# A change to a kernel

A Trainium2 kernel in raw Bass. Each change is traced through the code before it is run; then its result is given, and at the end why.

## The inputs

From the reference program:

~~~python
D_MODEL = 1024
BATCH = 1
SEQ = 512
DEPTH = 2
GRID_W = 64
CTX_LEN = 256
HEAD_DIM = 64
NA_HEADS = 6
NA_DIM = NA_HEADS * HEAD_DIM
NA_ROWS = 8
NA_COLS = 16
NA_QBLOCK = 16
NA_KSPAN = 32
HG_HEADS = 6
HG_DK = 64
HG_DV = 64
HG_DIM = HG_HEADS * HG_DV
HG_CHUNK = 64
CONV_DIM = 256
CONV_WIDTH = 3
MIX_DIM = NA_DIM + HG_DIM + CONV_DIM
N_EXPERTS = 16
EXPERT_DIM = 512
EC_CAPACITY_FACTOR = 2
ROPE_BASE = 10000.0
NORM_EPS = 1e-6
N_MOD = 6
N_A_LAYERS = DEPTH // 2
N_B_LAYERS = DEPTH - N_A_LAYERS
A_HEADS = D_MODEL // (2 * HEAD_DIM)
A_VDIM = 2 * HEAD_DIM
A_QK_WIDTH = A_HEADS * 2 * HEAD_DIM
A_V_WIDTH = A_HEADS * A_VDIM
B_HEADS = D_MODEL // HEAD_DIM
B_WIDTH = B_HEADS * HEAD_DIM
FFN_HIDDEN = 256 * ((8 * D_MODEL // 3 + 255) // 256)
BLOCK_Q = 128
NUM_BUCKETS = 32
MAX_DISTANCE = 128
N_MOD_2 = 9
EPS = 1e-6
_drawn_inputs = setup_inputs
def setup_inputs(seed=0):
    out = dict(first_inputs(seed))
    for name, value in second_inputs(seed + 1).items():
        if name != "x":
            out[name + "_2"] = value
    return out
def setup_inputs(seed=0):
    import zlib
    import numpy as np
    out = dict(_drawn_inputs(seed))
    spreads = {}
    factors = {'na_q_norm': 8.0,
     'na_k_norm': 8.0,
     'na_rpb': 6.395,
     'hg_norm': 3.269,
     'norm_g_2': 7.381,
     'a_lambda_2': 37.638,
     'a_subln_g_2': 25.517,
     'kv_ada_b_2': 7.976,
     'kv_norm_g_2': 8.0,
     'final_g_2': 8.079}
    for name, (base, spread) in spreads.items():
        noise = np.random.default_rng([zlib.crc32(name.encode()), seed]).standard_normal(out[name].shape)
        drawn = base * np.exp(spread * noise) if base else spread * noise
        out[name] = jnp.asarray(drawn.astype(out[name].dtype))
    for name, factor in factors.items():
        out[name] = (out[name] * factor).astype(out[name].dtype)
    return out
~~~

## The kernel

This version passes the check below. Parts that the changes do not touch are left out, as marked.

~~~python
from contextlib import ExitStack
import numpy as np
import concourse.bass as bass
from concourse import mybir
F32 = mybir.dt.float32
I32 = mybir.dt.int32
U32 = mybir.dt.uint32
F32R = mybir.dt.float32r
ALU = mybir.AluOpType
ACT = mybir.ActivationFunctionType
AX = mybir.AxisListType.X
P = 128
D = 1024
KT = D // P
NLAT, NCTX = 512, 256
# ... lines 16 to 20 left out
GRID_W, NA_ROWS, NA_COLS = 64, 8, 16
# ... lines 22 to 31 left out
FT = FFN // P
FT_TILES = -(-FT // KT)
A_HEADS, B_HEADS = 8, 16
# ... lines 35 to 38 left out
TILE = KT * P
# ... lines 40 to 60 left out
PCOL, N_PARAM = param_columns()
# ... lines 62 to 95 left out
def bias_tables(rpb):
# ... lines 97 to 99 left out
    for j, tiles in ((0, (3, 0)), (1, (0, 1)), (3, (2, 3))):
        qc = BLOCK * j + p % BLOCK
        first = np.clip(qc - NA_COLS // 2, 0, GRID_W - NA_COLS)
# ... lines 103 to 135 left out
FIRST = {}
_g = 0
for _name, _count in PLAN:
    FIRST[_name] = _g
# ... lines 140 to 144 left out
class Signal:
    def __init__(self, ctx, nc, name):
        self.sem = ctx.enter_context(nc.semaphore(name))
        self.count = 0
    def reserve(self, n):
        base = self.count
        self.count += n
        return base
def build(nc, wtile, wahead, wmod, wshift, conds, params, consts, rope, onehot, biases, x_in, out, dbg=None, dbg_name="X", upto=99, limit=10 ** 9):
    with ExitStack() as ctx:
        def sb(name, n):
            return ctx.enter_context(nc.sbuf_tensor(name, [P, n], F32))
# ... lines 157 to 160 left out
        X = sb_split("X", KT * NTOK)
        H = sb_split("H", 8192)
        ring = sb_split("ring", SLOTS * TILE)
        PB = sb_split("PB", 23552)
# ... lines 165 to 175 left out
        rb = spare[:, 0:NTOK]
        X_R, H_R, ring_R, PB_R, small_R, spare_R = (nc.alloc_sbuf_tensor_at(f"{name}_r", [P, n], F32R, offset=byte) for name, (byte, n) in (*((x, at_byte[x]) for x in ("X", "H", "ring", "PB", "small", "spare")),))
# ... lines 178 to 181 left out
        x_save = nc.dram_tensor("x_save", (P, KT * NTOK), F32, kind="Internal").ap()
# ... lines 183 to 186 left out
        frow_save = nc.dram_tensor("frow_save", (1, B_HEADS * NLAT), F32, kind="Internal").ap()
        sig = lambda name: Signal(ctx, nc, name)
# ... lines 189 to 229 left out
        tile_normed, tile_high = sig("tile_normed"), sig("tile_high")
        square_ready, square_added, squares_summed = sig("square_ready"), sig("square_added"), sig("squares_summed")
        norm_ready, root_ready = sig("norm_ready"), sig("root_ready")
        kv_saved, kv_loaded = sig("kv_saved"), sig("kv_loaded")
        rel_in, rel_ready, rel_saved, rel_loaded = sig("rel_in"), sig("rel_ready"), sig("rel_saved"), sig("rel_loaded")
        rel_spread, input_added = sig("rel_spread"), sig("input_added")
# ... lines 236 to 242 stand in the diff
        prod_ready, hid_split = sig("prod_ready"), sig("hid_split")
        gate_log, gate_low, gate_key, gate_sig = sig("gate_log"), sig("gate_low"), sig("gate_key"), sig("gate_sig")
        gate_full, scan_ready = sig("gate_full"), sig("scan_ready")
        between_copied, between_cleared = sig("between_copied"), sig("between_cleared")
# ... lines 247 to 252 left out
        pr = lambda name, i=0, n=1: par[:, PCOL[name] + i:PCOL[name] + i + n]
# ... lines 254 to 259 left out
        mcol = lambda which, i: mods[cur[0]][:, 72 * which + i:72 * which + i + 1]
# ... lines 261 to 266 left out
        COND_FFN = Xv[:, 0:4, NLAT:NTOK]
        MOD_FFN = [quarters(spare[:, 0:TILE]), quarters(spare[:, TILE:2 * TILE]), Xv[:, 4:8, NLAT:NTOK]]
# ... lines 269 to 298 left out
        def _(sp):
# ... lines 300 to 303 left out
            def rows(i):
                sp.dma_start(X[:, 2 * i * NTOK:2 * (i + 1) * NTOK], x_in[:, 2 * i * NTOK:2 * (i + 1) * NTOK]).then_inc(x_in_part[i].sem, 16)
            sp.dma_start(PB[:, N_PT * NTOK:N_PT * NTOK + 2 * D], conds[:, 0:2 * D].broadcast_to([P, 2 * D])).then_inc(cond_loaded.sem, 16)
# ... lines 307 to 322 left out
            def refill(i, count):
                for j in range(count):
                    g = j + i * SLOTS
                    sp.wait_ge(tile_used, g - SLOTS + 1)
                    src = wtile[g] if isinstance(g, int) else wtile[bass.ds(g, 1)].rearrange("o p n -> (o p) n")
                    sp.dma_start(slot(j), src).then_inc(loaded[j], 16)
# ... lines 329 to 343 left out
        class Modulation:
            def __init__(self, runs, buffers, crows, steps, ready=0):
                self.jobs = [(MOD_FIRST[name] + i, which, col + i, width) for name, first, n, which, col, width in runs for i in range(first, first + n)]
                self.buffers, self.crows, self.steps, self.ready = buffers, crows, steps, ready
                n, nb = len(self.jobs), len(buffers)
                self.base = [mod_in[b].reserve(16 * len(range(b, n, nb))) for b in range(nb)]
                self.b_used = mod_used.reserve(n)
# ... lines 351 to 367 left out
        def begin(squares):
# ... lines 369 to 379 left out
            def sca(eng):
                eng.dma_start(OH[0:N_BUCKETS + 1, :], onehot[0:N_BUCKETS + 1, :]).then_inc(rel_in.sem, 16)
                eng.wait_ge(cond_loaded.sem, n_cond)
                for i in range(2):
                    row = PB[:, N_PT * NTOK + i * D:N_PT * NTOK + (i + 1) * D]
                    nc.scalar.activation(row, row, ACT.Silu).then_inc(cond_ready.sem, 1)
                eng.wait_ge(params_in.sem, n_par)
                nc.scalar.activation(pr("cond", 0, 16), pr("cond", 0, 16), ACT.Silu).then_inc(cond_columns.sem, 1)
                nc.scalar.preload_act_table_set(LOG_EXP)
                eng.wait_ge(part_ready.sem, step)
                nc.scalar.activation(tiny[:, 12:24], tiny[:, 0:12], ACT.Exp).then_inc(part_used.sem, 1)
# ... lines 391 to 395 left out
            def vec(eng):
# ... lines 397 to 429 left out
        class LoadedSquares:
            banks, on_gpsimd = (6, 7), False
            def __init__(self):
                self.b_ready, self.b_sum = square_ready.reserve(KT), squares_summed.reserve(1)
                self.b_root = root_ready.count
                self.b_saved = cond_saved.reserve(16) + 16
            def sca(self, eng, before_last):
                for k in range(KT):
                    if k % 2 == 0:
                        eng.wait_ge(x_in_part[k // 2].sem, 16)
                    nc.scalar.activation(Hv[:, k, :], Xv[:, k, :], ACT.Square).then_inc(square_ready.sem, 1)
                eng.dma_start(COND_3, conds[:, 2 * D:3 * D].broadcast_to([P, D])).then_inc(cond_loaded.sem, 16)
                before_last(eng)
# ... lines 443 to 488 left out
        WIDE = ((part(H, 0, NTOK), part(X, 0, NTOK)), (part(H_R, 0, NTOK), part(X_R, 0, NTOK)))
        SLIM = ((part(H, 0, NLAT), part(H, KT * NLAT, NLAT)), (part(H_R, 0, NLAT), part(H_R, KT * NLAT, NLAT)))
        OVER = ((part(PB, 0, NLAT), part(PB, KT * NLAT, NLAT)), (part(PB_R, 0, NLAT), part(PB_R, KT * NLAT, NLAT)))
# ... lines 492 to 499 left out
            def __init__(self, updated, with_ctx, buffers, banks=(6, 7), last=(1, 1), by_part=False, freed=None, moved=None, taken=0):
                self.taken = taken
                self.updated, self.buffers, self.banks, self.freed, self.moved = updated, buffers, banks, freed, moved
                self.parts = token_parts(with_ctx)
                self.direct = [KT - last[w] for _, _, w in self.parts]
                order = [(k, w) for w in range(len(self.parts)) for k in range(KT)] if by_part else [(k, w) for k in range(KT) for w in range(len(self.parts))]
                self.order, self.place = order, {x: i for i, x in enumerate(order)}
                self.adds = [(k, w) for k, w in order if 1 <= k < self.direct[w]]
                self.added = {x: i for i, x in enumerate(self.adds)}
                self.b_ready, self.b_added, self.b_sum = square_ready.reserve(len(order)), square_added.reserve(len(self.adds)), squares_summed.reserve(1)
                self.total = [spare[:, 1280 + a:1280 + b] for a, b, w in self.parts]
                self.on_gpsimd = max(self.direct) == 0
            def square(self, k, w):
                return self.buffers[w][k % len(self.buffers[w])]
            def sca(self, eng, before_last):
                nc.scalar.preload_act_table_set(LOG_EXP)
                for k, w in self.order:
                    if k < self.taken:
                        continue
                    if (k, w) == (KT - 1, 0) and not self.on_gpsimd:
                        before_last(eng)
                    self.one(eng, k, w)
# ... lines 522 to 559 left out
        def norm_modulate(weight, shift, scale, with_ctx, squares, split=None, temp=None, saved=None, weights=None, flowing=True, loads=None, emitted=None, awake=True):
# ... lines 561 to 625 left out
        class NextNorm:
            def __init__(self, weight, shift, scale, weights):
                self.weight, self.shift, self.scale, self.weights = weight, shift, scale, weights
                self.ready, self.highs, self.lows = norm_ready.reserve(KT), tile_high.reserve(KT), tile_normed.reserve(KT)
            def vec(self, eng):
                V(eng, nc.vector.scalar_tensor_tensor(coef[:, 0:KT], mods[cur[0]][:, self.scale:self.scale + KT], 1.0, self.weight, ALU.add, ALU.mult))
                for k in range(KT):
                    nc.vector.scalar_tensor_tensor(SLIM_TEMP(k, 0, NLAT), Xv[:, k, 0:NLAT], coef[:, k:k + 1], rb[:, 0:NLAT], ALU.mult, ALU.mult).then_inc(norm_ready.sem, 1)
                for j in range(2):
                    self.weights[1](eng, j)
                for k in range(KT):
                    eng.wait_ge(tile_high.sem, self.highs + k + 1)
                    nc.vector.scalar_tensor_tensor(SLIM[1][1](k, 0, NLAT), SLIM_TEMP(k, 0, NLAT), mcol(0, self.shift + k), SLIM[1][0](k, 0, NLAT).bitcast(F32),
                                                   ALU.add, ALU.subtract).then_inc(tile_normed.sem, 1)
            def sca(self, eng):
                for k in range(KT):
                    eng.wait_ge(norm_ready.sem, self.ready + k + 1)
                    nc.scalar.activation(SLIM[1][0](k, 0, NLAT), SLIM_TEMP(k, 0, NLAT), ACT.Identity, bias=mcol(0, self.shift + k)).then_inc(tile_high.sem, 1)
                for j in range(2):
                    self.weights[0](eng, j)
# ... lines 646 to 648 left out
        SLIM_TEMP = part(H, KT * NLAT, NLAT)
        OVER_TEMP = part(PB, KT * NLAT, NLAT)
        WIDE_TEMP = part(PB, 8 * NTOK, NTOK)
        def first_pair(eng, weights, out, src, parts, normed, order=range(KT), after=None):
            halves = [weights[3](eng, j) for j in range(2)]
            for x, k in enumerate(order):
                eng.wait_ge(tile_high.sem, normed[0] + x + 1)
# ... lines 656 to 661 left out
            for j in range(2):
                for x, k in enumerate(order):
                    if j == 0:
                        eng.wait_ge(tile_normed.sem, normed[1] + x + 1)
# ... lines 666 to 668 left out
        def weight_parts(g0, n, high=lambda j: small_R[:, (j % 2) * TILE:(j % 2 + 1) * TILE], ahead=2, settled=None):
            low = lambda g: ring_R[:, (g % SLOTS) * TILE:(g % SLOTS + 1) * TILE]
            hi0, lo0 = high_ready.reserve(n), low_ready.reserve(n)
            def split_high(eng, j, copy=nc.scalar.copy):
                filled(eng, g0 + j)
                if j >= ahead:
                    eng.wait_ge(tile_used, g0 + j - ahead + 1)
                elif settled is not None:
                    eng.wait_ge(tile_used, settled)
                copy(high(j), slot(g0 + j)).then_inc(high_ready.sem, 1)
            def split_low(eng, j):
                eng.wait_ge(high_ready.sem, hi0 + j + 1)
                nc.vector.tensor_tensor(low(g0 + j), slot(g0 + j), high(j).bitcast(F32), ALU.subtract).then_inc(low_ready.sem, 1)
# ... lines 682 to 691 left out
        def project(name, first, n, src, dest, with_ctx, scale=1.0, weights=None, normed=None, beside=None, form=None, loads=None, inside=None, more=0, early=None, ahead=None):
            g0 = FIRST[name] + first
            form = form or (lambda j: (ACT.Copy, scale))
            both = [form(j)[0] != ACT.Copy for j in range(n)]
            on_dve = [with_ctx[j] and not both[j] for j in range(n)]
# ... lines 697 to 722 left out
            def sca(eng):
                for j in range(0 if weights else 2):
                    split_high(eng, j)
                for j in range(n):
# ... lines 727 to 732 left out
                    eng.wait_ge(tile_used, g0 + j + 1)
# ... lines 734 to 742 left out
            def vec(eng):
                for j in range(0 if weights else 2):
                    split_low(eng, j)
                for j in range(n):
                    if j + 2 < n + more:
                        split_low(eng, j + 2)
                    if on_dve[j]:
                        eng.wait_ge(tile_used, g0 + j + 1)
# ... lines 751 to 761 left out
            def fetch(eng):
                if early is not None:
                    early(eng)
                else:
                    eng.wait_ge(tile_normed.sem, normed[1] + 1)
# ... lines 767 to 769 left out
        def project_rows(name, first, groups, width, src, dest, n_tok, weights, freed, beside=None, inside=None, following=None, ahead=None):
            g0 = FIRST[name] + first
# ... lines 772 to 813 left out
            def sca(eng):
                for j in range(n):
# ... lines 816 to 825 left out
                    if j % 4 == 3:
                        eng.wait_ge(tile_used, g0 + j + 1)
# ... lines 828 to 832 left out
            def vec(eng):
                for j in range(n):
                    if j >= 2:
                        split_low(eng, first + j)
                    if beside is not None and j == 1:
                        beside.magnitude(eng)
                    if beside is not None and j == 4:
                        beside.running(eng)
                    if inside is not None and j in (4, 5, 6):
                        inside.rotate(eng, 2 * j - 8)
                        inside.rotate(eng, 2 * j - 7)
                if following is not None:
                    following.vec(eng)
                if ahead is not None:
# ... lines 847 to 858 stand in the diff
            turned = lambda k: bank[4 + k % 4]
            def ten(eng):
                for k in range(KT if rows else 0):
                    if k >= 4:
                        eng.wait_ge(tile_normed.sem, normed[1] + k - 3)
                    for t in range(4):
                        mm = nc.tensor.transpose(turned(k)[:, t * P:(t + 1) * P], rows[0](k, t), ident)
                    mm.then_inc(out_turned.sem, 1)
                first_pair(eng, weights, lambda j, w: bank[2 * j + w], parts_at, lambda j: parts, normed, order, after)
                for j in range(2, KT):
                    eng.wait_ge(dve_freed.sem, fv + j - 1)
                    for w_part, x_parts in passes(eng, j):
                        last = len(x_parts) == 1
                        for k in range(KT):
                            for x in x_parts:
                                for a, e, w in parts:
                                    mm = nc.tensor.matmul(bank[2 * (j % 2) + w][:, 0:e - a], w_part[:, k * P:(k + 1) * P], parts_at[1][x](k, a, e),
# ... lines 876 to 882 stand in the diff
                        eng.wait_ge(out_turned.sem, bt + k + 1)
                        ins = nc.scalar.activation(parts_at[1][0](k, 0, end), turned(k), ACT.Copy, scale=rows[1])
                    else:
                        ins = nc.scalar.copy(parts_at[1][0](k, 0, end), src[:, k, 0:end])
                    ins.then_inc(tile_high.sem, 1)
                for j in range(2, KT):
# ... lines 889 to 895 stand in the diff
                    high = parts_at[1][0](k, 0, end).bitcast(F32)
                    if rows:
                        ins = nc.vector.scalar_tensor_tensor(parts_at[1][1](k, 0, end), turned(k), rows[1], high, ALU.mult, ALU.subtract)
                    else:
                        ins = nc.vector.tensor_tensor(parts_at[1][1](k, 0, end), src[:, k, 0:end], high, ALU.subtract)
                    ins.then_inc(tile_normed.sem, 1)
                if loaded_x is not None:
                    eng.wait_ge(x_loaded.sem, loaded_x)
                for j in range(KT):
                    if j + 2 < KT:
                        split_low(eng, j + 2)
                    eng.wait_ge(tile_used, g0 + j + 1)
                    for a, e, w in parts:
                        ins = nc.vector.scalar_tensor_tensor(Xv[:, j, a:e], bank[2 * (j % 2) + w][:, 0:e - a], gate(w, j),
# ... lines 910 to 912 left out
        class InputTiles:
            def __init__(self, l, need_ctx, mods_done):
                self.l, self.mods_done = l, mods_done
                self.end = NTOK if need_ctx else NLAT
                self.items = [(T_Q + i, pr("qn", l), token_parts(need_ctx)) for i in range(3)] + [(T_K + i, pr("kn", l), token_parts(True)) for i in range(3)]
                self.n = len(self.items)
                self.b_sq, self.b_sum, self.b_read, self.b_root, self.b_sc = (z.reserve(self.n) for z in (head_squared, head_summed, head_read, head_root, head_scaled))
                self.rope, self.moved, self.conv = rope_loaded.reserve(16) + 16, rope_moved.reserve(128) + 128, conv_moved.reserve(16) + 16
                for z in bias_loaded:
                    z.reserve(16)
                self.turned = head_scaled.reserve(2 * NA_TILES) + NA_TILES
                self.saved = values_moved.reserve(96) + 16
                self.values = self.saved + 80
# ... lines 926 to 939 left out
            def sca(self, eng, j):
                i, odd = divmod(j - 10, 2)
                if odd or not 0 <= i < self.n:
                    return
                work, end = self.work(i), self.items[i][2][-1][1]
                eng.wait_ge(head_summed.sem, self.b_sum + i + 1)
                for a, b, w in self.items[i][2]:
                    ins = nc.scalar.activation(work[:, a:b], bank[4 + w][:, 0:b - a], ACT.Ln, bias=cn("eps", 0, 1), scale=1.0 / DH)
                ins.then_inc(head_read.sem, 1)
                eng.wait_ge(head_read.sem, self.b_read + i + 1)
                nc.scalar.activation(work[:, 0:end], work[:, 0:end], ACT.Exp, scale=-0.5).then_inc(head_root.sem, 1)
            def squares(self, eng, j):
# ... lines 952 to 954 left out
                tile, _, parts = self.items[i]
# ... lines 956 to 964 left out
            def vec(self, eng, j):
                if 6 <= j < 16:
                    self.conv_step(eng, *divmod(j - 6, 5))
                i, odd = divmod(j - 10, 2)
                if odd or not 0 <= i < self.n:
                    return
                tile, weight, parts = self.items[i]
                end = parts[-1][1]
                eng.wait_ge(head_root.sem, self.b_root + i + 1)
                nc.vector.scalar_tensor_tensor(pt(tile, 0, end), pt(tile, 0, end), weight, self.work(i)[:, 0:end], ALU.mult, ALU.mult).then_inc(head_scaled.sem, 1)
            def conv_step(self, eng, i, step):
# ... lines 976 to 978 left out
                parts = token_parts(end == NTOK)
# ... lines 980 to 1036 left out
            def move(self, eng):
                end = self.end
                eng.wait_ge(tile_used, FIRST[f"win_{self.l}"] + N_PT + 8)
# ... lines 1040 to 1043 left out
                if self.l == 0:
                    eng.wait_ge(rel_saved.sem, 16)
                    eng.dma_start(rel_rows, rel_once.broadcast_to([A_HEADS, P, REL_W])).then_inc(rel_spread.sem, 16)
        ROPE = H[:, KT * NTOK:KT * NTOK + 2 * NLAT]
        QK = PB[:, T_Q * NTOK:(T_Q + 6) * NTOK].rearrange("p (k t) -> p k t", k=6)
        TURNED = PB[:, T_CC * NTOK:(T_CC + 4) * NTOK].rearrange("p (k t) -> p k t", k=6)
# ... lines 1050 to 1056 stand in the diff
            b_sr, b_tk = B(scores_ready), B(scores_taken)
            b_mx, b_ex, b_or, b_oc = B(max_ready), B(exp_ready), B(out_ready), B(out_copied)
            sets = lambda u: sc_sets[u % NS]
            rounds = lambda u: [range(r, min(r + 4, 2 * units[u]["nk"] // P)) for r in range(0, 2 * units[u]["nk"] // P, 4)]
            tb = turn_banks
# ... lines 1062 to 1065 left out
            turned = [units[u]["out"] is None for u in range(n)]
# ... lines 1067 to 1128 left out
            def sca(eng):
# ... lines 1130 to 1135 left out
                for u in range(n):
                    for r, tiles in enumerate(rounds(u)):
                        if r % 2 == 0 or odd_on_act:
                            ready, copied_, first = ((probsT_ready, probsT_copied, b_ta + n_a[u]), (hidT_ready, hidT_copied, b_td + n_d[u]))[r % 2]
                            eng.wait_ge(ready.sem, first + r // 2 + 1)
                            if u >= 2:
                                eng.wait_ge(out_ready.sem, b_or + u - 1)
                            nc.scalar.copy(ET[u % 2][:, tiles[0] * P:(tiles[-1] + 1) * P], bank[tb[r % 2]][:, 0:len(tiles) * P]).then_inc(copied_.sem, 1)
                    exponentials(eng, u + 1)
# ... lines 1145 to 1151 stand in the diff
                    outputs[2](eng)
            def maxima(eng, u):
                if u >= n:
                    return
# ... lines 1156 to 1161 left out
                units[u]["pre"](eng, Sv(u), sets(u)).then_inc(scores_taken.sem, 1)
                eng.wait_ge(scores_taken.sem, b_tk + u + 1)
                nc.vector.tensor_reduce(mx(u), Sv(u), AX, ALU.max, negate=True).then_inc(max_ready.sem, 1)
            def vec(eng):
                for u in range(n + 2):
# ... lines 1167 to 1171 left out
                    if u < n:
                        for r, tiles in enumerate(rounds(u)):
                            if r % 2 and not odd_on_act:
# ... lines 1175 to 1177 left out
                                nc.vector.tensor_copy(ET[u % 2][:, tiles[0] * P:(tiles[-1] + 1) * P], bank[tb[1]][:, 0:len(tiles) * P]).then_inc(hidT_copied.sem, 1)
                    if u >= 2:
                        x = u - 2
                        w = units[x]["width"]
                        eng.wait_ge(out_ready.sem, b_or + x + 1)
                        if turned[x]:
                            eng.wait_ge(scale_copied.sem, b_sc + n_t[x] + 1)
                            dst = units[x]["dst"]
                            flat = (lambda ap: ap) if len(dst.shape) == 2 else (lambda ap: ap.rearrange("p (r c) -> p r c", c=BLOCK))
                            ins = nc.vector.tensor_tensor(dst, flat(ob(x)[:, 0:P]), flat(scale(x)), ALU.mult)
                        else:
                            eng.wait_ge(recip_ready.sem, b_rc + x + 1)
                            ins = units[x]["out"](eng, ob(x)[:, 0:2 * w].rearrange("p (m e) -> p m e", m=2), sm(x))
# ... lines 1191 to 1196 stand in the diff
                    outputs[3](eng)
            def run(ready, values=lambda eng: None, moves=None):
                stage(flowing=True, tensor=lambda eng: ten(eng, ready, values), scalar=sca, vector=vec, **(dict(gpsimd=moves) if moves is not None else {}))
            return (lambda eng: scores(eng, 0)), (lambda eng: exponentials(eng, 0)), (lambda eng: maxima(eng, 0)), run
        SN = [PB[:, 2 * NTOK:2 * NTOK + 4 * LOCAL], X[:, 2 * BIAS_PAIR:2 * BIAS_PAIR + 4 * LOCAL]]
        EN = [PB[:, 4 * NTOK:4 * NTOK + 4 * LOCAL], H[:, KT * NTOK:KT * NTOK + 4 * LOCAL]]
# ... lines 1203 to 1210 left out
        def neighbourhood(l):
            units = []
            for pair in range(NA_TILES):
                for j in range(NLAT // P):
# ... lines 1215 to 1221 left out
                    def pre(eng, S, bs, pair=pair, j=j, table=table):
                        if j == 0:
                            eng.wait_ge(bias_loaded[pair].sem, 16 * (l + 1))
# ... lines 1225 to 1234 left out
        def context_attention():
            units = []
# ... lines 1237 to 1247 left out
        def recurrence(l, need_ctx, moved, reload, weights):
# ... lines 1249 to 1254 left out
            NC = TT
# ... lines 1256 to 1285 left out
            order = [[4, 5, 0, 1, 2, 3], [5, 4, 3, 2, 1, 0]]
            units = [(c, v, order[d][v], d, i) for c, (d, i) in enumerate(cells) for v in range(NC)]
# ... lines 1288 to 1305 left out
            normed = tile_high.reserve(KT), tile_normed.reserve(KT)
# ... lines 1307 to 1319 left out
            def ten(eng):
                def scores(u):
# ... lines 1322 to 1326 left out
                    if wanted[u]:
# ... lines 1328 to 1333 left out
                        for m, half in enumerate(halves):
                            lv = levels(c)[m]
                            keys = padded(c) if m == 2 else lv
                            for base in range(0, P, 2 * half):
                                kb, qb = base + half * d, base + half * (1 - d)
                                row, rows = (kb, half) if m < 2 else (base, 2 * half)
# ... lines 1340 to 1365 left out
                def output(u):
# ... lines 1367 to 1404 left out
            def sca(eng):
# ... lines 1406 to 1742 left out
            def __init__(self, l, with_ctx, b_no):
                self.l, self.with_ctx, self.b_no = l, with_ctx, b_no
                self.ntt = TT if with_ctx else NLAT // P
                self.rows = CAP_LAT + (CAP_CTX if with_ctx else 0)
                self.n_tok = 2 * self.ntt
                self.parts = token_parts(with_ctx)
                self.b_rs, self.b_rc = router_summed.reserve(1), router_copied.reserve(len(self.parts))
                self.b_lg, self.b_sh, self.b_ex, self.b_af, self.b_at = (z.reserve(1) for z in (logits_ready, shift_ready, exp_ready, aff_ready, affT_ready))
                self.b_pk, self.b_pt, self.b_ix = (z.reserve(1) for z in (pick_ready, pickT_ready, index_ready))
                self.b_tk, self.b_tc, self.b_ts = tok_ready.reserve(self.n_tok), tok_copied.reserve(self.n_tok), tok_stored.reserve(16 * self.ntt)
                self.logits = bank[0][:, 0:self.ntt * N_EXP].rearrange("p (t e) -> p t e", t=self.ntt)
                self.row_of = picks[0:self.rows, 0:N_EXP].bitcast(U32) if with_ctx else picks[:, 0:N_EXP // 2].bitcast(U32)
# ... lines 1755 to 1792 left out
            def sca(self, eng):
                eng.wait_ge(router_summed.sem, self.b_rs + 1)
                nc.scalar.copy(self.by_expert[:, 0:NLAT], bank[7]).then_inc(router_copied.sem, 1)
                eng.wait_ge(shift_ready.sem, self.b_sh + 1)
                nc.scalar.activation(self.aff[:, 0:self.ntt, :], self.aff[:, 0:self.ntt, :], ACT.Exp).then_inc(exp_ready.sem, 1)
                for u in range(self.n_tok):
                    t, half = divmod(u, 2)
                    eng.wait_ge(tok_ready.sem, self.b_tk + u + 1)
                    nc.scalar.copy(self.HT[:, t, 512 * half:512 * half + 512], bank[self.tok_bank[u % 4]][:, :]).then_inc(tok_copied.sem, 1)
# ... lines 1802 to 2075 left out
        def latent_experts(l, with_ctx, b_no):
# ... lines 2077 to 2178 left out
            def sca(eng):
# ... lines 2180 to 2183 left out
                def put(e):
# ... lines 2185 to 2188 left out
                    for s in range(2):
                        at = slice(M * s, M * s + M)
                        nc.scalar.activation(high[e // 2 % 2][r, 512 * s:512 * s + 512], bank[6 + e % 2][at, :], ACT.Copy, scale=gate_of[at, e:e + 1]).then_inc(mix_high.sem, 1)
# ... lines 2192 to 2202 left out
            def vec(eng):
# ... lines 2204 to 2213 left out
                def add(g, k):
                    eng.wait_ge(mix_summed.sem, b_ms + KT * g + k + 1)
                    nc.vector.scalar_tensor_tensor(Xv[:, k, 0:NLAT], mix_bank(g, k), mcol(0, 40 + k), Xv[:, k, 0:NLAT], ALU.mult, ALU.add).then_inc(mix_added.sem, 1)
# ... lines 2217 to 2231 left out
            def poo(eng):
                def bring(v):
                    for x in range(bounds[v], bounds[v + 1]):
                        eng.dma_start(places[x], wahead[x]).then_inc(ahead_in[v].sem, 16)
                eng.wait_ge(tile_used, g0)
# ... lines 2237 to 2250 left out
        def swiglu_weights(l, s):
            high = [small_R[:, 0:TILE], PB_R[:, 2 * FT * NLAT:2 * FT * NLAT + TILE]]
            first = FIRST[f"ffi_{l}{s}"]
            return weight_parts(first, 2 * FT + KT * FT_TILES, lambda j: high[j % 2], settled=first - (1 if (l, s) != (0, 0) else 0))
        def swiglu(l, s, gate, weights, normed, squares, beside=None, freed=None):
            g0 = FIRST[f"ffi_{l}{s}"]
# ... lines 2257 to 2294 left out
            def sca(eng):
                for p in range(FT):
                    split_high(eng, 2 * p + 2)
                    eng.wait_ge(tile_used, g0 + 2 * p + 1)
                    if p >= 2:
                        eng.wait_ge(hid_split.sem, b_hs + p - 1)
                    nc.scalar.activation(SGF[p % 2], bank[2 * (p % 2)][:, :], ACT.Silu).then_inc(gate_ready.sem, 1)
                    split_high(eng, 2 * p + 3)
                    eng.wait_ge(prod_ready.sem, b_pr + p + 1)
                    nc.scalar.copy(hid(0, p), SGF[p % 2]).then_inc(hid_ready.sem, 1)
                for t in range(2, n_out):
                    split_high(eng, n_in + t)
                    if t >= 5 and t % FT_TILES == 2:
                        squares.early(eng, t // FT_TILES - 1)
            def vec(eng):
                for p in range(FT):
# ... lines 2311 to 2313 left out
                    eng.wait_ge(tile_used, g0 + 2 * p + 2)
# ... lines 2315 to 2337 left out
            def fetch(eng):
                eng.wait_ge(tile_normed.sem, normed[1] + KT)
                beside[0].fetch(eng)
            stage(flowing=True, tensor=ten, scalar=sca, vector=vec, **(dict(gpsimd=fetch) if beside is not None else {}))
        QK2 = lambda i: PB[:, i * NLAT:(i + 1) * NLAT]
        V2 = PB[:, 8192:8192 + 4096].rearrange("p (t n) -> p t n", t=4)
        S3 = [PB[:, 16384 + b * 2 * NLAT:16384 + (b + 1) * 2 * NLAT] for b in range(2)]
        ET3 = [PB[:, 18432 + b * 2 * NLAT:18432 + (b + 1) * 2 * NLAT] for b in range(2)]
        BT2 = PB[:, 20480:20480 + 2048].rearrange("p (h n) -> p h n", h=A_HEADS)
        OTOK = H[:, 0:4096].rearrange("p (j n) -> p j n", j=4)
        SQ = H[:, 4096:4608].rearrange("p (j n) -> p j n", j=4)
        KV = PB[:, 11776:11776 + 8192]
        O4 = PB[:, 4096:8192].rearrange("p (k t) -> p k t", k=KT)
        S4 = [PB[:, 8192 + b * 2 * NLAT:8192 + (b + 1) * 2 * NLAT] for b in range(2)]
        ET4 = [PB[:, 20480 + b * 2 * NLAT:20480 + (b + 1) * 2 * NLAT] for b in range(2)]
# ... lines 2353 to 2358 stand in the diff
            units = []
            for h in range(A_HEADS):
                for j in (range(4) if h % 2 == 0 else range(3, -1, -1)):
                    nk = (j + 1) * P
                    far = max(0, nk - 2 * P)
                    def pre(eng, S, bs, h=h, nk=nk, far=far):
                        if (h, nk) == (0, P):
                            eng.wait_ge(rel_loaded.sem, rel_end)
                        if far:
                            nc.vector.tensor_scalar(S[:, :, 0:far], two_banks(bs, nk)[:, :, 0:far], DH ** -0.5, BT2[:, h, 0:1], ALU.mult, ALU.add)
                        bias = BT2[:, h, 2 * P - (nk - far):2 * P].unsqueeze(1).broadcast_to([P, 2, nk - far])
                        return nc.vector.scalar_tensor_tensor(S[:, :, far:nk], two_banks(bs, nk)[:, :, far:nk], DH ** -0.5, bias, ALU.mult, ALU.add)
# ... lines 2371 to 2382 left out
            tok_rows = lambda h, j: OTOK[:, j, h * P:(h + 1) * P]
            BIG = 2.0 ** 62
            def on_act(eng, u):
# ... lines 2386 to 2408 left out
            def on_dve(eng, u, copied):
# ... lines 2410 to 2428 left out
            def last_on_act(eng):
                squares(eng, A_HEADS - 1)
                roots(eng, GROUPS - 1)
                scaled(eng, A_HEADS - 2)
                scaled(eng, A_HEADS - 1)
# ... lines 2434 to 2443 stand in the diff
            following = next_norm()
            freed = project("kvw", 0, 8, OVER, lambda j, w: KV[:, j * NLAT:(j + 1) * NLAT], no_ctx(8), weights=weights, normed=normed, inside=Forget, more=2)
            project_rows("kvw", 8, 2, 512, OVER, lambda c, t: KV[:, 4096 + t * D + 512 * c:4096 + t * D + 512 * c + 512], 4, weights, freed, Forget, following=following)
            return following
        class Forget:
            high, low = PB_R[:, 20480:20656], PB_R[:, 20736:20912]
            z, t1, t2 = (PB[0:B_HEADS, a:a + NLAT] for a in (20992, 21504, 22016))
# ... lines 2451 to 2456 left out
            def sca(eng, j):
                if j == 2:
                    nc.scalar.copy(Forget.high, pr("fgate_w", 0, 176)).then_inc(forget_high.sem, 1)
            def vec(eng, j):
                if j == 4:
                    eng.wait_ge(forget_high.sem, 1)
                    nc.vector.tensor_tensor(Forget.low, pr("fgate_w", 0, 176), Forget.high.bitcast(F32), ALU.subtract).then_inc(forget_low.sem, 1)
# ... lines 2464 to 2476 left out
            def logarithm(eng):
                eng.wait_ge(forget_taken.sem, 1)
                A(eng, nc.scalar.activation(Forget.t1, Forget.t1, ACT.Exp))
                nc.scalar.activation(Forget.t1, Forget.t1, ACT.Ln, bias=con[0:B_HEADS, CCOL["ones"]:CCOL["ones"] + 1]).then_inc(forget_log.sem, 1)
# ... lines 2481 to 2485 left out
            def turn(eng):
# ... lines 2487 to 2489 left out
                mm.then_inc(forget_turned.sem, 1)
            def keep(eng):
                eng.dma_start(kv_save, KV).then_inc(kv_saved.sem, 16)
                eng.wait_ge(forget_ready.sem, 1)
                eng.dma_start(frow_save.rearrange("o (h t) -> (o h) t", h=B_HEADS), Forget.z).then_inc(kv_saved.sem, 16)
                eng.wait_ge(forget_turned.sem, 1)
                nc.scalar.copy(FQ.rearrange("p j h -> p (j h)"), bank[3][:, 0:4 * B_HEADS]).then_inc(forget_kept.sem, 1)
        def load_shared(eng):
            eng.wait_ge(kv_saved.sem, 32)
            eng.dma_start(KV, kv_save).then_inc(kv_loaded.sem, 16)
            eng.dma_start(FK[0].rearrange("p h k -> p (h k)"), frow_save[:, 0:2 * NLAT].broadcast_to([P, 2 * NLAT])).then_inc(bias_near.sem, 16)
        def load_relative(eng):
            eng.wait_ge(rel_spread.sem, 16)
# ... lines 2503 to 2517 stand in the diff
                            ins = nc.vector.scalar_tensor_tensor(S[:, m, :], row, FQ[:, j, h:h + 1], bank[bs[m]][:, 0:nk], ALU.add, ALU.add)
                        V(eng, ins)
                        causal = cn("causal", 0, P).unsqueeze(1).broadcast_to([P, 2, P])
                        return nc.vector.tensor_tensor(S[:, :, nk - P:nk], S[:, :, nk - P:nk], causal, ALU.add)
                    units.append(dict(
# ... lines 2523 to 2529 stand in the diff
                first_scores(eng)
# ... lines 2531 to 2537 stand in the diff
            need_ctx = l < DEPTH - 1
            cur[0] = l
            if upto <= 1: break
            if l:
                saved = x_saved.reserve(32) + 32
                cond_in = cond_loaded.reserve(16) + 16
                def keep(eng, k, w):
# ... lines 2545 to 2547 left out
                    if w == 1 and k == 7:
                        eng.dma_start(PB[:, N_PT * NTOK:N_PT * NTOK + 3 * D], cond_save.broadcast_to([P, 3 * D])).then_inc(cond_loaded.sem, 16)
# ... lines 2550 to 2554 left out
            normed = norm_modulate(pr("norm1", 8 * l, 8), 0, 8, True, squares, WIDE, WIDE_TEMP, saved if l else None, weights, loads=None if l else squares.loads, awake=l > 0)
# ... lines 2556 to 2568 left out
            freed = project(f"win_{l}", 0, N_PT, WIDE, dest(IN_ORDER), [need_ctx or j not in n_ctx_free for j in range(N_PT)],
                            weights=weights, normed=normed, beside=besides[l], inside=inside, more=2, early=None if l else lambda eng: eng.wait_ge(root_ready.sem, squares.b_root + 1),
                            form=lambda j: (ACT.Silu, 1.0) if j >= T_G else (ACT.Copy, DH ** -0.5 if T_HQ <= j < T_F else 1.0))
            if upto <= 3: break
            first_scores, first_exponentials, first_maxima, attend = attention(neighbourhood(l) + (context_attention() if need_ctx else []), SN, EN, rb[:, 0:256], [(2, 3), (0, 1)], (4, 5), True)
# ... lines 2574 to 2576 left out
            copied = project_rows(f"win_{l}", N_PT, 2, NA_DIM, WIDE, lambda c, t: (VN, VI)[c][:, t, :], TT, weights, freed, None, inside,
                                  ahead=(rotated_scores, first_exponentials, first_maxima))
# ... lines 2579 to 2589 left out
            begun = recurrence(l, need_ctx, inside.conv, lambda eng, l=l: eng.dma_start(X[:, :], x_save if l else x_in).then_inc(x_loaded.sem, 16), weights)
# ... lines 2591 to 2597 left out
        if upto >= 20:
            for l in range(DEPTH):
                cur[0] = l
                if l == 1:
                    following = shared_kv(squares, lambda: NextNorm(pr("norm_g", 24 * l, 8), 0, 8, swiglu_weights(l, 0)))
                    normed, weights = (following.highs, following.lows), following.weights
                else:
                    cond_in = cond_loaded.reserve(64) + 64
                    def restore(eng, k, w):
                        if k < 4:
                            eng.dma_start(Xv[:, k, NLAT:NTOK], cond_save[:, 2 * D + 256 * k:2 * D + 256 * (k + 1)].broadcast_to([P, 256])).then_inc(cond_loaded.sem, 16)
                    weights = swiglu_weights(l, 0)
                    squares = Squares(updated, False, [lines(PB, 5120, KT, NLAT)], (5, 0), (KT, 1), True, lambda eng: updated(eng, 1, 0), restore)
                    normed = norm_modulate(pr("norm_g", 24 * l, 8), 0, 8, False, squares, SLIM, SLIM_TEMP, None, weights)
                first = (Modulation([("mod2_0", 16, 56, 0, 0, 1), ("mod2_1", 0, 24, 1, 0, 1)], MOD_FFN, [COND_FFN], 2 * FT, cond_in),
                         [(0, 1, 16, 56, pr("ada_b", 16, 56)), (1, 1, 0, 24, pr("ada_b", 72, 24))]) if l == 0 else None
                squares = Squares(None, False, SLIM_SQUARES, taken=KT - 1)
                swiglu(l, 0, 16, weights, normed, squares, first, (kv_saved.sem, 32) if l else None)
# ... lines 2616 to 2618 left out
                normed = norm_modulate(pr("norm_g", 24 * l + 8, 8), 24, 32, False, squares, SLIM, SLIM_TEMP, None, weights,
# ... lines 2620 to 2624 left out
                normed = norm_modulate(pr("norm_g", 24 * l + 16, 8), 48, 56, False, squares, SLIM, SLIM_TEMP, None, weights)
# ... lines 2626 to 2662 left out
def expert_tiles(gate, up, down):
    ins = [np.concatenate([row_tiles(g), row_tiles(u)]) for g, u in zip(gate, up)]
    outs = [w.reshape(4, P, TILE) for w in down]
    order = [ins[0]]
# ... lines 2667 to 2669 left out
def lay_out(inputs):
    a = {k: np.asarray(v) for k, v in inputs.items()}
    fam = {}
    for l in range(DEPTH):
# ... lines 2674 to 2678 left out
        if l:
            ahead = np.array([is_ahead(i) for i in range(12 * N_EXP)])
            wahead, fam[f"exp_{l}"] = fam[f"exp_{l}"][ahead], fam[f"exp_{l}"][~ahead]
        fam[f"mod2_{l}"] = turned_tiles(a["ada_w_2"][l])
        for s in range(2):
            order = np.arange(2 * FT).reshape(2, FT).T.ravel()
# ... lines 2685 to 2689 left out
    fam["wo0"], fam["wq"], fam["wo1"] = (feature_tiles(a[n][0]) for n in ("a_w_o_2", "b_w_q_2", "b_w_o_2"))
# ... lines 2691 to 2723 left out
~~~

## The check

Each version is built for the chip and then run in the instruction-level simulator with its race detector on. The run must end, and the outputs must be finite and agree with the reference within bounds. A version can fail by a data race, a semaphore race, a deadlock, NaN or inf, wrong values, a read of memory that it has not written, or a refusal by the build. The simulator fills memory that was never written with NaN and refuses most reads of bytes that still belong to an earlier tile. The race detector takes semaphore waits and drains, with what follows from them, as order. Queue order serves between TensorE's matmuls and transposes, except in the row-tile case below; on another engine it does not order a compute instruction's write after an earlier compute instruction's read, whatever the distance. It also counts as data races, when nothing orders them, two engines on one PSUM bank and 32-partition quadrant, reads included; two matmuls from different row tiles of one tiling mode into one bank and quadrant; and two Pool instructions in which different Q7 cores both read or both write the same 16 partitions, the cores being counted from each operand's start partition. A wait on an engine's compute instruction covers its earlier compute instructions. Most reads of SBUF or PSUM bytes last written under another tensor's name are refused, padding included.

## Change 1, to the kernel above

~~~diff
--- before.py
+++ after.py
@@ -236,7 +236,7 @@
         lam_ready = sig("lam_ready")
         forget_summed, forget_taken, forget_log, forget_ready = sig("forget_summed"), sig("forget_taken"), sig("forget_log"), sig("forget_ready")
         forget_high, forget_low, forget_kept = sig("forget_high"), sig("forget_low"), sig("forget_kept")
-        forget_turned, bias_near, bias_far = sig("forget_turned"), sig("bias_near"), sig("bias_far")
+        forget_turned, bias_near, bias_mid, bias_far = sig("forget_turned"), sig("bias_near"), sig("bias_mid"), sig("bias_far")
         out_squared, out_scale, out_scaled, out_turned = sig("out_squared"), sig("out_scale"), sig("out_scaled"), sig("out_turned")
         out_bounded = sig("out_bounded")
         expo_ready, decay_ready, cell_ready = sig("expo_ready"), sig("decay_ready"), sig("cell_ready")
@@ -847,12 +847,12 @@
                     ahead[2](eng)
             stage(flowing=True, tensor=ten, scalar=sca, vector=vec, **(dict(gpsimd=inside.fetch) if inside is not None else {}))
             return fa + n_tok * groups
-        def residual(name, src, gate, with_ctx, parts_at, squares, loaded_x=None, rows=None, begun=None):
+        def residual(name, src, gate, with_ctx, parts_at, squares, loaded_x=None, rows=None, begun=None, split=None):
             g0 = FIRST[name]
             fv = dve_freed.reserve(KT)
             squares.updated = lambda eng, k, w: eng.wait_ge(dve_freed.sem, fv + k + 1)
             parts = token_parts(with_ctx)
-            normed, weights, order, after = begun or ((tile_high.reserve(KT), tile_normed.reserve(KT)), weight_parts(g0, KT), range(KT), None)
+            normed, weights, order, after = begun or ((tile_high.reserve(KT), tile_normed.reserve(KT)), split or weight_parts(g0, KT), range(KT), None)
             split_high, split_low, passes, _ = weights
             end = NTOK if with_ctx else NLAT
             bt = out_turned.reserve(KT) if rows else 0
@@ -876,7 +876,7 @@
                                                           start=(not last and k == 0 and x == 0), stop=(last and k == KT - 1))
                     mm.then_inc(tile_used, 1)
             def sca(eng):
-                for j in range(0 if begun else 2):
+                for j in range(0 if begun or split else 2):
                     split_high(eng, j)
                 for k in range(0 if begun else KT):
                     if rows:
@@ -889,7 +889,7 @@
                     split_high(eng, j)
                     squares.early(eng, j - 2)
             def vec(eng):
-                for j in range(0 if begun else 2):
+                for j in range(0 if begun or split else 2):
                     split_low(eng, j)
                 for k in range(0 if begun else KT):
                     eng.wait_ge(tile_high.sem, normed[0] + k + 1)
@@ -1050,7 +1050,7 @@
         QP = [H[:, 7168:7168 + NLAT], H[:, 7680:7680 + NLAT], PB[:, 23040:23040 + NLAT]]
         VP = [PB[:, (T_Q + t) * NTOK:(T_Q + t) * NTOK + NA_DIM] for t in range(3)] + [PB[:, 2 * NTOK + 4 * LOCAL:2 * NTOK + 4 * LOCAL + NA_DIM]]
         BT = [spare[:, 256:256 + BIAS_PAIR], X[:, 0:BIAS_PAIR], X[:, BIAS_PAIR:2 * BIAS_PAIR]]
-        def attention(units, S, ET, stats, sc_sets, turn_banks, odd_on_act=False, outputs=None):
+        def attention(units, S, ET, stats, sc_sets, turn_banks, odd_on_act=False, outputs=None, beside=None):
             n = len(units)
             NS = len(sc_sets)
             B = lambda s, k=n: s.reserve(k)
@@ -1145,7 +1145,11 @@
                     copy_scale(u - 1)
                     if outputs is not None and u >= 3:
                         outputs[0](eng, u - 3)
+                    if beside is not None:
+                        beside.sca(eng, u)
                 copy_scale(n - 1)
+                if beside is not None:
+                    beside.sca(eng, n)
                 if outputs is not None:
                     for u in range(n - 3, n):
                         outputs[0](eng, u)
@@ -1191,6 +1195,8 @@
                         ins.then_inc(out_copied.sem, 1)
                     if outputs is not None and u >= 4:
                         outputs[1](eng, u - 4, b_oc + u - 3)
+                    if beside is not None:
+                        beside.vec(eng, u)
                 if outputs is not None:
                     for u in range(n - 2, n):
                         outputs[1](eng, u, b_oc + u + 1)
@@ -2353,6 +2359,16 @@
         FK = [PB[:, 22528:23552].rearrange("p (h k) -> p h k", h=2), H[:, 0:(B_HEADS - 2) * NLAT].rearrange("p (h k) -> p h k", h=B_HEADS - 2)]
         FQ = X[:, NLAT:NLAT + 4 * B_HEADS].rearrange("p (j h) -> p j h", j=4)
         no_ctx = lambda n: [False] * n
+        class OutputWeights:
+            def __init__(self, name, places, units):
+                high = [PB_R[:, a:a + TILE] for a in places]
+                self.parts, self.first = weight_parts(FIRST[name], KT, lambda j: high[j % 2]), units - 2
+            def sca(self, eng, u):
+                if 0 <= u - self.first < 2:
+                    self.parts[0](eng, u - self.first)
+            def vec(self, eng, u):
+                if 0 <= u - self.first - 1 < 2:
+                    self.parts[1](eng, u - self.first - 1)
         def differential(weights, normed, taken):
             freed = project("qkv", 0, 16, SLIM, lambda j, w: QK2(j), no_ctx(16), weights=weights, normed=normed, more=2)
             rel_end = 16
@@ -2434,10 +2450,11 @@
             def last_on_dve(eng):
                 bounds(eng, GROUPS - 1)
                 factors(eng, GROUPS - 1)
-            *ahead, attend = attention(units, S3, ET3, rb[:, 0:128], [(4, 5), (0, 1)], (2, 3), True, (on_act, on_dve, last_on_act, last_on_dve))
+            output = OutputWeights("wo0", (12288, 13312), len(units))
+            *ahead, attend = attention(units, S3, ET3, rb[:, 0:128], [(4, 5), (0, 1)], (2, 3), True, (on_act, on_dve, last_on_act, last_on_dve), output)
             copied = project_rows("qkv", 16, 2, 512, SLIM, lambda c, t: V2[:, t, 512 * c:512 * c + 512], 4, weights, freed, ahead=ahead)
             attend(lambda eng: eng.wait_ge(act_freed.sem, copied))
-            residual("wo0", None, lambda w, j: mcol(0, 40 + j), False, OVER, taken, rows=(lambda k, t: tok_rows(k, t), pr("subln")))
+            residual("wo0", None, lambda w, j: mcol(0, 40 + j), False, OVER, taken, rows=(lambda k, t: tok_rows(k, t), pr("subln")), split=output.parts)
         def shared_kv(squares, next_norm):
             weights = weight_parts(FIRST["kvw"], 16, settled=FIRST["kvw"] - 1)
             normed = norm_modulate(pr("kv_g", 0, 8), 72, 80, False, squares, OVER, OVER_TEMP, None, weights)
@@ -2503,15 +2520,16 @@
             eng.dma_start(BT2, bass.AP(tensor=rel_rows.tensor, offset=P - 1, ap=[[REL_W - 1, P], [P * REL_W, A_HEADS], [1, 2 * P]])).then_inc(rel_loaded.sem, 16)
         def forgetting(weights, normed, squares):
             def far_rows(eng):
-                eng.dma_start(FK[1].rearrange("p h k -> p (h k)"), frow_save[:, 2 * NLAT:].broadcast_to([P, (B_HEADS - 2) * NLAT])).then_inc(bias_far.sem, 16)
+                for a, b, arrived in ((0, 2, bias_mid), (2, B_HEADS - 2, bias_far)):
+                    eng.dma_start(FK[1][:, a:b, :].rearrange("p h k -> p (h k)"), frow_save[:, (2 + a) * NLAT:(2 + b) * NLAT].broadcast_to([P, (b - a) * NLAT])).then_inc(arrived.sem, 16)
             V3 = KV[:, 4096:8192].rearrange("p (t n) -> p t n", t=4)
             units = []
             for pair in range(B_HEADS // 2):
                 for j in (range(4) if pair % 2 == 0 else range(3, -1, -1)):
                     nk = (j + 1) * P
                     def pre(eng, S, bs, pair=pair, j=j, nk=nk):
-                        if (pair, j) in ((0, 0), (1, 3)):
-                            eng.wait_ge((bias_near, bias_far)[pair].sem, 16)
+                        if (pair, j) in ((0, 0), (1, 3), (2, 0)):
+                            eng.wait_ge((bias_near, bias_mid, bias_far)[pair].sem, 16)
                         for m in range(2):
                             h = 2 * pair + m
                             row = FK[0][:, h, 0:nk] if h < 2 else FK[1][:, h - 2, 0:nk]
@@ -2523,7 +2541,8 @@
                         nk=nk, width=DH, pre=pre, out=None, dst=O4[:, pair, j * P:(j + 1) * P],
                         qk=[(m, 0, nk, QK2(pair)[64 * m:64 * m + 64, j * P:(j + 1) * P], KV[64 * m:64 * m + 64, pair * NLAT:pair * NLAT + nk]) for m in range(2)],
                         pv=lambda m, t, pair=pair: V3[:, t, (2 * pair + m) * DH:(2 * pair + m + 1) * DH]))
-            first_scores, first_exponentials, first_maxima, attend = attention(units, S4, ET4, rb[:, 0:128], [(4, 5), (0, 1)], (2, 3), True)
+            output = OutputWeights("wo1", (22528, 10240), len(units))
+            first_scores, first_exponentials, first_maxima, attend = attention(units, S4, ET4, rb[:, 0:128], [(4, 5), (0, 1)], (2, 3), True, beside=output)
             def shared_scores(eng):
                 eng.wait_ge(act_freed.sem, act_freed.count - 7)
                 eng.wait_ge(kv_loaded.sem, 16)
@@ -2531,7 +2550,7 @@
             freed = project("wq", 0, 8, SLIM, lambda j, w: QK2(j), no_ctx(8), scale=DH ** -0.5, weights=weights, normed=normed,
                             loads=far_rows, ahead=(shared_scores, first_exponentials, first_maxima))
             attend(lambda eng: eng.wait_ge(act_freed.sem, freed[0]))
-            residual("wo1", O4, lambda w, j: mcol(0, 40 + j), False, SLIM, squares)
+            residual("wo1", O4, lambda w, j: mcol(0, 40 + j), False, SLIM, squares, split=output.parts)
         first_squares = LoadedSquares()
         begin(first_squares)
         for l in range(DEPTH):
~~~

### Trace

1. The hunks, in order.
   - A signal `bias_mid` is added.
   - `residual` gains `split`, which replaces its own `weight_parts` and skips the first two `split_high`/`split_low`.
   - `attention` gains `beside`. ACT calls `beside.sca(eng, u)` at the end of each unit and once with n. DVE calls `beside.vec(eng, u)` at the end of each loop trip.
   - `OutputWeights` puts the high parts in `PB_R` at given places.
   - "wo0" uses (12288, 13312) and "wo1" uses (22528, 10240).
   - `far_rows` becomes two DMAs, and `pre` waits at three units.

2. Trips. Both attentions have 8*4 = 32 units, so `first` = 30. ACT at u=30 does `split_high` 0 and at u=31 does 1; its extra call with u=32 gives 2, which is rejected. DVE uses `u - first - 1`: u=31 does `split_low` 0 and u=32 does 1. `for u in range(n + 2)` reaches 33, so both run. u=33 gives 2 and does nothing. Each part is made exactly once, and `residual` continues at j=2.

3. Can the reserved bases be out of order? `weight_parts` reserves `high_ready` and `low_ready` when it is built. `OutputWeights("wo0", ...)` is built after `project("qkv", 0, 16, ... weights=weights ...)` and before `project_rows("qkv", ...)`, and both use a `weights` object that already existed. The "wo1" object is built before `project("wq", ...)`, again with an existing `weights`. So the new range lies after that of qkv or wq, and their last splits come in stages before unit 30 of attention. Counts and increments agree.

4. Does a wait close a cycle? `split_high` 0 waits on `filled(eng, g0)`. `refill` needs `tile_used` of `g - SLOTS + 1`. Every qkv (or wq) tile is consumed before the attention's last units, so tiles g0 and g0+1 can load without any use of wo tiles. Because j < `ahead` and `settled` is None, there is no `tile_used` wait.

   DVE trip 31 waits for `high_ready` hi0+1, which ACT gives at the end of u=30. By then ACT has needed `exponentials(eng, 31)`, whose maximum belongs to unit 31. The exact place of `maxima` in the DVE loop is left out, but unit 31's maximum likely precedes the tail of DVE trip 31. Trip 32 waits for ACT's u=31, which handles probabilities 31, scale 30 and output 28; its visible waits on `out_ready` are on PE. DVE trips up to 31 have delivered outputs up to 29. No visible wait of ACT u=31 needs what lies after the end of DVE trip 32. No cycle shows.

5. wo0 places. `QK2` with 16 tiles takes PB 0–8192, `V2` 8192–12288, `S3` 16384–18432, `ET3` 18432–20480, `BT2` 20480–22528. The two tiles of 1024 cover 12288–14336, which is free. Earlier content is the hidden tensor of `swiglu(0, 0)`: FT = 22, so it runs to 2*22*512 = 22528. Its readers are matmuls older than the qkv matmuls. PE matmuls complete in program order, and ACT's wait on `probsT_ready` comes after them. `OVER` takes PB 0–8192 in the residual, clear of 12288.

6. Afterwards, `KV` starts at 11776 and its second tile at 12288 overlaps the wo0 high part. It is written in shared_kv, after kvw matmuls and a whole swiglu. `swiglu(0, 1)` writes its hidden values over that range only after waiting on its own `tile_used` counts, which exceed those of wo0. Closed.

7. wo1 places. `QK2` 0–4096, `O4` 4096–8192, `S4` 8192–10240, `KV` 11776–19968, `ET4` 20480–22528, `FK[0]` 22528–23552. The place 10240–11264 lies between S4 and KV. The place 22528–23552 is exactly FK[0], so does ACT overwrite rows still read? `row = FK[0][:, h, 0:nk] if h < 2` reads it only in pair 0, units 0 to 3. ACT's exponentials for later units wait on `max_ready`, and a wait covers DVE's earlier instructions. At u=30 those reads are 26 units behind. The DMA that filled FK[0] was itself waited for through `bias_near`. Ordered.

8. Next user of 22528: `swiglu_weights(1, 1)` has `high[1]` there, with `settled=first - 1`. The wo1 tiles at 22528 are the even ones, the last being tile 6. `tile_used` ≥ first - 1 = g0 + 7 means tiles 0 to 6 are done. Tile 7 sits at 10240. `high[0]` is in `small_R`, which wo1 no longer touches. The count suits the order of places; reversed places would not have been covered by it.

9. Names. The high part is written by `copy(high(j), slot(g0 + j))` into `PB_R`, read by DVE as the same tensor bitcast, and read by matmul as `PB_R`. The low part goes to `ring_R` in place after `high_ready`. Each later read of PB there follows a new write under PB. The operands are SBUF to SBUF on ACT and DVE, both legal. Copy is filler in every ScalarE table set by the Trainium skill's account of ScalarE, so Exp's set is undisturbed.

10. Later tiles: `split_high(2)` reuses place 0 with `tile_used` ≥ g0 + 1, meaning tile 0 is used. `split_low(2)` waits hi0 + 3. The first `copy` in the wo1 residual writes H without a visible wait, but the moved splits carried only `filled` and `high_ready`. Nothing that ordered H left with them.

11. Bias rows. FK[1] has 14 heads. The DMAs take a:b = 0:2 from columns 1024:2048 and 2:14 from 2048:8192; sizes 1024 and 6144 match the destinations. Pair 1 (heads 2, 3) reads indices 0, 1 and starts at j=3, where `bias_mid` is awaited. Pair 2 (heads 4, 5) reads indices 2, 3 and starts at j=0, where `bias_far` is awaited. Each semaphore receives one DMA's 16, so no mixed completion can satisfy it: the Trainium skill's DMA page warns about two DMAs in flight sharing one semaphore, and here they do not. Both follow the same wait that guarded the single DMA against readers of H.

12. Open places: the squares buffers of the wo0 residual (lines 2620 to 2624) and the scale buffers in lines 1067 to 1128 are left out, as is the total of semaphores. `SLIM_SQUARES` serves swiglu stages that fill PB, which makes PB unlikely for it. No printed line conflicts.

13. Weighing: no certain fault is found. The riskiest access is ACT's write over FK[0] at PB 22528; it is closed by `max_ready` for units after pair 0, and its reuse by `settled=first - 1`. The forecast is that the version passes, with the unseen buffers as the remaining risk.

Verdict before the run: it passes the check (chance of passing: 83 in 100).

### Result

The version passed the check.

## Why change 1 passed

A near version failed with a semaphore race:

~~~text
SemaphoreRace: DVE (I-29732) waits for semaphore $232 bias_far >= 16, which can be met by Activation (I-28664) (incremented it to 16) and also by Activation (I-28665) (incremented it to 32): on hardware the wait may pass after either.
~~~

From that version to this one:

~~~diff
--- before.py
+++ after.py
@@ -237,5 +237,5 @@
         forget_summed, forget_taken, forget_log, forget_ready = sig("forget_summed"), sig("forget_taken"), sig("forget_log"), sig("forget_ready")
         forget_high, forget_low, forget_kept = sig("forget_high"), sig("forget_low"), sig("forget_kept")
-        forget_turned, bias_near, bias_far = sig("forget_turned"), sig("bias_near"), sig("bias_far")
+        forget_turned, bias_near, bias_mid, bias_far = sig("forget_turned"), sig("bias_near"), sig("bias_mid"), sig("bias_far")
         out_squared, out_scale, out_scaled, out_turned = sig("out_squared"), sig("out_scale"), sig("out_scaled"), sig("out_turned")
         out_bounded = sig("out_bounded")
@@ -2521,6 +2521,6 @@
         def forgetting(weights, normed, squares):
             def far_rows(eng):
-                for a, b in ((0, 2), (2, B_HEADS - 2)):
-                    eng.dma_start(FK[1][:, a:b, :].rearrange("p h k -> p (h k)"), frow_save[:, (2 + a) * NLAT:(2 + b) * NLAT].broadcast_to([P, (b - a) * NLAT])).then_inc(bias_far.sem, 16)
+                for a, b, arrived in ((0, 2, bias_mid), (2, B_HEADS - 2, bias_far)):
+                    eng.dma_start(FK[1][:, a:b, :].rearrange("p h k -> p (h k)"), frow_save[:, (2 + a) * NLAT:(2 + b) * NLAT].broadcast_to([P, (b - a) * NLAT])).then_inc(arrived.sem, 16)
             V3 = KV[:, 4096:8192].rearrange("p (t n) -> p t n", t=4)
             units = []
@@ -2530,5 +2530,5 @@
                     def pre(eng, S, bs, pair=pair, j=j, nk=nk):
                         if (pair, j) in ((0, 0), (1, 3), (2, 0)):
-                            eng.wait_ge((bias_near, bias_far, bias_far)[pair].sem, 16 * max(pair, 1))
+                            eng.wait_ge((bias_near, bias_mid, bias_far)[pair].sem, 16)
                         for m in range(2):
                             h = 2 * pair + m
~~~

The weak point is the split load of `FK[1]`. `far_rows` issues two DMAs from Activation with no wait between them. Here heads 2 and 3 raise `bias_mid`, awaited at `(1, 3)`. Heads 4 to 15 raise `bias_far`, awaited at `(2, 0)`. Each semaphore gets one increment of 16, so `>= 16` means all rows of that load have landed.

In the near version both DMAs raised `bias_far`, and the waits were 16 at pair 1 and 32 at pair 2. The message names the wait for 16 (DVE I-29732) and both increments (I-28664, I-28665). The Trainium skill's DMA page gives the rule: a DMA's 16 is made of per-engine completions, and two DMAs in flight on one semaphore can fill a count together. The first wait could then pass with part of heads 2 and 3 missing. The wait for 32 needs both loads whole and is not the one named.

The early weight splits hold too. The wo0 parts lie in PB 12288 to 14336, clear of `V2` and `S3`. The wo1 part at 22528 replaces `FK[0]`, last read by unit 3, and ACT has passed the `max_ready` waits of much later units by then.

On a chip. No chip run of this version is shown, and a pass in the simulator leaves that open.

The trace in hindsight. The forecast was right. Step 11 decided it: it matched each wait with a single DMA's 16 and named the shared-semaphore hazard that the near version then hit.

Step 7's "At u=30 those reads are 26 units behind" is false: the last reader of `FK[0]` is unit 3, so the distance is 27.

Step 12 guessed where `SLIM_SQUARES` lies. Step 4 rested on the left-out place of `maxima`, and step 8 on tile numbers from the left-out `PLAN`. The run settles, for this checker, the open doubts on the squares and scale buffers and on the semaphore total.

To carry over. When one DMA is split so that a consumer can start on the first part, check that each part raises its own semaphore, or that the later part's increment is ordered after the earlier part's or after the consumer's wait, since otherwise a wait for 16 on a shared one can be met by completions of either part.
